# A change to a kernel

A Trainium2 kernel in Tile. Each change is traced through the code before it is run; then its result is given, and at the end why.

## The inputs

From the reference program:

~~~python
D_MODEL = 1024
BATCH = 1
SEQ = 256
DEPTH = 2
BRANCH_W = 512
N_BRANCH = 3
D_FF = 2816
MACARON_W = 0.5
EPS = 1e-6
NEG_INF = -1e30
GM_GROUPS = 4
GM_CH = BRANCH_W // GM_GROUPS
GM_CHUNK = 128
NSA_HEADS = 8
NSA_KV_GROUPS = 2
NSA_HPG = NSA_HEADS // NSA_KV_GROUPS
HEAD_DIM = 64
ROT_DIM = HEAD_DIM // 4
ROPE_THETA = 500000.0
CMP_BLOCK = 32
CMP_STRIDE = 16
CMP_HIDDEN = 2 * HEAD_DIM
SLC_BLOCK = 64
SLC_TOPK = 16
WINDOW = 512
NSA_QCHUNK = 64
FORCE_SCORE = 1e4
CONV_W = 3
A_COLS = 2 * BRANCH_W
Q_COLS = NSA_HEADS * HEAD_DIM
KV_COLS = 6 * NSA_KV_GROUPS * HEAD_DIM
NG_COLS = 3 * NSA_HEADS
C_COLS = 3 * BRANCH_W
IN_COLS = A_COLS + Q_COLS + KV_COLS + NG_COLS + C_COLS
IN_SPLITS = (A_COLS, A_COLS + Q_COLS, A_COLS + Q_COLS + KV_COLS,
             A_COLS + Q_COLS + KV_COLS + NG_COLS)
kernel_name = "hybrid_gmlp_nsa_shortconv_macaron"
_first_inputs = setup_inputs
_narrow_inputs = setup_inputs
~~~

The reference program's inputs, by name, type and shape:

~~~text
x: float32 [1, 256, 1024]
c: float32 [1, 1024]
mod_w: float32 [2, 1024, 9216]
mod_b: float32 [2, 9216]
norm_g: float32 [2, 6, 1024]
ffn_w13: float32 [2, 2, 1024, 5632]
ffn_w2: float32 [2, 2, 2816, 1024]
w_in: float32 [2, 1024, 3864]
gm_ln_g: float32 [2, 512]
gm_ln_b: float32 [2, 512]
gm_ws: float32 [2, 4, 128, 128]
gm_bs: float32 [2, 4, 128]
cmp_pe: float32 [2, 2, 32, 64]
cmp_w1: float32 [2, 2, 2048, 128]
cmp_w2: float32 [2, 2, 128, 64]
conv_w: float32 [2, 3, 512]
w_branch: float32 [2, 3, 512, 1024]
w_gate: float32 [2, 1024, 3072]
w_out: float32 [2, 1024, 1024]
~~~

## The kernel

This version passes the check below. Parts that the changes do not touch are left out, as marked.

~~~python
from collections import deque
from contextlib import ExitStack
import concourse.bass as bass
import concourse.tile as tile
from concourse import mybir
from concourse._compat import with_exitstack
from concourse.masks import make_identity
F32 = mybir.dt.float32
F32R = mybir.dt.float32r
BF16 = mybir.dt.bfloat16
AF = mybir.ActivationFunctionType
ALU = mybir.AluOpType
AX = mybir.AxisListType
PSUM = bass.MemoryType.PSUM
L = 2
S = 256
D = 1024
FF = 2816
P = 128
NT = 2
NCH = FF // 256
EPS = 1e-6
NEG = -1e30
GELU_C = 0.035677408136300125
GELU_K = 22.363860002236387
RAW_BUFS = 3
UNIT_BUFS = 8
HOLD_CH = 4
HOLD_END = 2
OUT_END = 4
OUT_AT = 3
S4 = 14
F1 = 3
F2 = (5, 6)
LAG = 2
PEND_AT = 4
MSTEP0 = (0, 1, 2, 4, 1, 2, 1, 2)
MSTEP = (2, 2, 1, 1, 1, 1, 1, 1, 1)
AFTER = (0, 0, 2, 3, 4, 5, 6, 6)
N0 = 4
S2 = 9
MIX_STEP = (2, 1, 1, 1, 0, 0, 0, 0, 1, 2, 2, 2)
N_PAIRS = L * (2 * 33 + 40 + 36)
def consts():
# ... lines 45 to 47 left out
    inv = (1.0 / (500000.0 ** (np.arange(0, 16, 2, dtype=np.float32) / 16.0))).astype(np.float32)
    ang = (pos[:, None] * inv[None, :]).astype(np.float32)
    cos, sin = np.cos(ang).astype(np.float32), np.sin(ang).astype(np.float32)
    cos16 = np.concatenate([cos, cos], 1).reshape(NT, P, 16).transpose(1, 0, 2)
    sin16 = np.concatenate([sin, sin], 1).reshape(NT, P, 16).transpose(1, 0, 2)
    q = np.arange(P)
    diag = np.where(q[None, :] <= q[:, None], 0.0, NEG).astype(np.float32)
    t = np.arange(S).reshape(NT, P).T
    end = np.arange(15) * 16 + 31
    ok = end[None, None, :] <= t[:, :, None]
    cbias = np.where(ok, 0.0, NEG).astype(np.float32)
    cone = ok.astype(np.float32)
    o["rope"] = np.concatenate([cos16.reshape(P, 32), sin16.reshape(P, 32)], 1)
    own = (np.arange(P)[:, None] // 15 == np.arange(8)[None, :]).astype(np.float32)
    o["mask"] = np.concatenate([diag, cbias.reshape(P, 30), cone.reshape(P, 30), own], 1)
    return o
@with_exitstack
def trunk(ctx: ExitStack, tc: tile.TileContext, order, x_in, c_in, wst, smalls, gmws, ng_rows, modb, lnrows, rope_c, mask_c, out):
    nc = tc.nc
    E = ctx.enter_context
    cp = E(tc.tile_pool(name="cp", bufs=1))
    rawp = E(tc.tile_pool(name="rawp", bufs=RAW_BUFS))
    wp = E(tc.tile_pool(name="wp", bufs=UNIT_BUFS))
    sp = E(tc.tile_pool(name="sp", bufs=1))
    ps_y = E(tc.tile_pool(name="ps_y", bufs=4, space=PSUM))
    ps_m = E(tc.tile_pool(name="ps_m", bufs=2, space=PSUM))
    ps_t = E(tc.tile_pool(name="ps_t", bufs=2, space=PSUM))
    V, A, G, T = nc.vector, nc.scalar, nc.gpsimd, nc.tensor
    def s4(name, shape=(P, NT, 512), dt=F32):
        return sp.tile(list(shape), dt, name=name, tag="s4", bufs=S4)
    def s2(name, shape=(P, NT, 256), dt=F32):
        return sp.tile(list(shape), dt, name=name, tag="s2", bufs=S2)
    def yt_tile(name, shape, dt=F32R):
        return sp.tile(list(shape), dt, name=name, tag="s4", bufs=S4)
    def sm(name, shape, bufs=4):
        return sp.tile(list(shape), F32, name=name, tag=name, bufs=bufs)
    def y_tile(name, n=2):
        return [ps_y.tile([P, 512], F32, name=name, tag="y") for _ in range(n)]
    def m_tile(name):
        return ps_m.tile([P, 512], F32, name=name, tag="m")
    def t_tile(name):
        return ps_t.tile([P, 512], F32, name=name, tag="t")
    sizes = [("cT", 8), ("ngT", L * 3 * 8), ("mbT", L * 6 * 8), ("conv", L * 12), ("pe", L * 32), ("bs", L * 4), ("cw2", L * 256)]
    tot = sum(n for _, n in sizes)
    sml = cp.tile([P, tot], F32, name="sml")
    early = 8 + L * 3 * 8 + L * 6 * 8
    crow1 = s4("crow1", (1, D))
    nc.sync.dma_start(crow1, c_in)
    nc.sync.dma_start(sml[:, :early], smalls[:, :early])
    view, at = {}, 0
    for n, w in sizes:
        view[n] = sml[:, at : at + w]
        at += w
    x_t = [cp.tile([P, D], F32, name=f"x{t}") for t in range(NT)]
    rope = cp.tile([P, 2, NT, 16], F32, name="rope")
    mask = cp.tile([P, 196], F32, name="mask")
    ident = cp.tile([P, P], F32, name="ident")
    make_identity(nc, ident)
    ones_r = cp.tile([P, P], F32R, name="ones_r")
    G.memset(ones_r.bitcast(F32), 1.0)
    mhalf = cp.tile([P, 16], F32, name="mhalf")
    G.memset(mhalf, -0.5)
    kcB = cp.tile([P, 2, 30], F32, name="kcB")
    G.memset(kcB, 0.0)
    cact = cp.tile([P, 8], F32, name="cact")
    cth = cp.tile([P, 8], F32, name="cth")
    A.activation(cth, view["cT"], AF.Tanh, scale=0.5)
    V.scalar_tensor_tensor(out=cact, in0=cth, scalar=1.0, in1=view["cT"], op0=ALU.add, op1=ALU.mult)
    V.tensor_scalar(cact, cact, 0.5, None, op0=ALU.mult)
    crow2 = s4("crow2", (1, D))
    A.activation(crow2, crow1, AF.Tanh, scale=0.5)
    V.scalar_tensor_tensor(out=crow2, in0=crow2, scalar=1.0, in1=crow1, op0=ALU.add, op1=ALU.mult)
    V.tensor_scalar(crow2, crow2, 0.5, None, op0=ALU.mult)
    crow = cp.tile([P, D], F32, name="crow")
    for h in range(2):
        pt = t_tile("crow")
        T.matmul(pt, lhsT=ones_r[0:1].bitcast(F32), rhs=crow2[:, h * 512 : (h + 1) * 512], start=True, stop=True)
        A.activation(crow[:, h * 512 : (h + 1) * 512], pt, AF.Copy)
    def load(desc, cols=2048):
        i = len(order)
        order.append(desc)
        raw = rawp.tile([P, 2048], F32, name="raw", tag="raw")
        nc.sync.dma_start(raw[:, :cols], wst[i, :, :cols])
        return raw
    def units(desc, width=1024):
        raw = load(desc, 2 * width)
        res = []
        for u in range(2):
            hi = wp.tile([P, 1024], F32R, name="hi", tag="hi")
            lo = wp.tile([P, 1024], F32R, name="lo", tag="lo")
            src = raw[:, u * width : (u + 1) * width]
            A.activation(hi[:, :width], src, AF.Copy)
            V.tensor_tensor(lo[:, :width], src, hi[:, :width].bitcast(F32), ALU.subtract)
            res.append((hi, lo))
        return res
    def mm3(o, xh, xl, wh, wl, start, stop):
        T.matmul(o, lhsT=xh, rhs=wh, start=start, stop=False)
        T.matmul(o, lhsT=xh, rhs=wl, start=False, stop=False)
        T.matmul(o, lhsT=xl, rhs=wh, start=False, stop=stop)
    def rows(ap2, n):
        return bass.AP(tensor=ap2.tensor, offset=ap2.offset, ap=[[0, P], [1, n]])
    mods = {}
    def mod_cols(l, i):
        raw_c = cp.tile([P, 8, 2], F32, name="mraw", tag="mraw", bufs=2)
        o = cp.tile([P, 8, 2], F32, name="mcol", tag="mcol", bufs=2)
        mods[(l, i)] = o
        mb = view["mbT"][:, (l * 3 + i) * 16 : (l * 3 + i + 1) * 16].rearrange("p (j k) -> p k j", j=2)
        for k in range(8):
# ... lines 156 to 161 left out
            if k < 7:
                yield
        if not (l == 0 and i == 0):
            V.tensor_tensor(o, raw_c, mb, ALU.add)
            V.scalar_tensor_tensor(out=o[:, :, 1], in0=o[:, :, 1], scalar=1.0, in1=view["ngT"][:, (l * 3 + i) * 8 : (l * 3 + i + 1) * 8], op0=ALU.add, op1=ALU.mult)
        yield
    def mod_gate(l, i):
        acc = s4("acc", (P, D))
        G.memset(acc, 0.0)
        G.dma_start(acc[0:1, :], modb[l, 3 * i + 2])
        for h in range(4):
# ... lines 173 to 176 left out
            if h < 3:
                yield
        o = cp.tile([P, D], F32, name="gate", tag="gate", bufs=1)
        nc.sync.dma_start(o, rows(ng_rows[l, i], D))
        ah, al = s4("ah", (P, D), F32R), s4("al", (P, D), F32R)
        A.activation(ah, acc, AF.Copy)
        V.tensor_tensor(al, acc, ah.bitcast(F32), ALU.subtract)
        yield
        for h in range(2):
            pt = t_tile("modg")
            hs = slice(h * 512, (h + 1) * 512)
            T.matmul(pt, lhsT=ones_r, rhs=ah[:, hs], start=True, stop=False)
            T.matmul(pt, lhsT=ones_r, rhs=al[:, hs], start=False, stop=True)
            V.scalar_tensor_tensor(out=o[:, hs], in0=pt, scalar=1.0 if i == 1 else 0.5, in1=o[:, hs], op0=ALU.mult, op1=ALU.mult)
        mods[(l, i, "g")] = o
        yield
    jobs = deque()
    def mod_step(n=1):
        for _ in range(n):
            while jobs:
                try:
                    next(jobs[0])
                    break
                except StopIteration:
                    jobs.popleft()
    def mod_all():
        while jobs:
            mod_step()
    def rstd(name, ss, n):
        v = sm(name + "v", [P, 2])
        V.tensor_scalar(v[:, 0:1], ss[:, 0:1], 1.0 / n, EPS, op0=ALU.mult, op1=ALU.add)
        V.scalar_tensor_tensor(out=v[:, 1:2], in0=ss[:, 1:2], scalar=1.0 / n, in1=v[:, 0:1], op0=ALU.mult, op1=ALU.add)
        r = sm(name + "r", [P, 1])
        G.tensor_tensor(r, v[:, 1:2], mhalf[:, 0:1], ALU.pow)
        return r
    def square(src, ss):
        j = cp.tile([P, 512], BF16, name="junk", tag="junk", bufs=2)
        A.activation(j, src, AF.Square, accum_out=ss)
    halves = [slice(0, 512), slice(512, 1024)]
    def post(t, y, g):
        ss = sm("ssy", [P, 2])
        u = s4("u", (P, D))
        for i, h in enumerate(halves):
            square(y[i], ss[:, i : i + 1])
            if i == 0:
                V.tensor_tensor(u[:, h], y[i], g[:, h], ALU.mult)
        r = rstd("ry", ss, D)
        V.tensor_tensor(u[:, h], y[i], g[:, h], ALU.mult)
        for h in halves:
            V.scalar_tensor_tensor(out=x_t[t][:, h], in0=u[:, h], scalar=r, in1=x_t[t][:, h], op0=ALU.mult, op1=ALU.add)
    def norm(t):
        ss = sm("ssx", [P, 2])
        for i, h in enumerate(halves):
            square(x_t[t][:, h], ss[:, i : i + 1])
        r = rstd("rx", ss, D)
        xn = s4("xn", (P, D))
        for h in halves:
            V.tensor_scalar(xn[:, h], x_t[t][:, h], r, None, op0=ALU.mult)
        return xn
    def modulate(t, xn, hT, mc):
        h32 = s4("h32", (P, 8, P))
        for hh in range(2):
            pt = t_tile("xT")
            for i in range(4):
                k = 4 * hh + i
                T.transpose(out=pt[:, i * P : (i + 1) * P], in_=xn[:, k * P : (k + 1) * P], identity=ident)
            for i in range(4):
                k = 4 * hh + i
# ... lines 245 to 252 left out
    def hT_tiles():
        return [cp.tile([P, 8, S], F32R, name=f"hT{i}", tag=f"hT{i}", bufs=1) for i in range(2)]
    def proj_steps(o, t, hT, us, width, kpu=2):
        n = len(us) * kpu
        for k in range(n):
            hi, lo = us[k // kpu]
            c = (k % kpu) * width
            ts = slice(t * P, (t + 1) * P)
            mm3(o, hT[0][:, k, ts], hT[1][:, k, ts], hi[:, c : c + width], lo[:, c : c + width], k == 0, k == n - 1)
            yield
    def proj(*args):
        for _ in proj_steps(*args):
            pass
# ... lines 266 to 285 left out
    def first_two(ps, us, widths, hT, pend):
        for t in range(NT):
            for i in range(2):
                for k, _ in enumerate(proj_steps(ps(i, t), t, hT, us[i], widths[i])):
                    if t == 0 and i == 1 and k == PEND_AT:
                        pend()
    def ffn(l, f, hT, pend, nxt):
        hid = {}
        def chunk_units(j):
            return units(("w13", l, f, j, 0)) + units(("w13", l, f, j, 1))
        def gate_t(t, pm, st):
            if t == 0:
                st["h"] = s2("ht")
            h = st["h"][:, t]
            A.activation(h, pm[:, :256], AF.Tanh, scale=0.5)
            V.scalar_tensor_tensor(out=h, in0=h, scalar=1.0, in1=pm[:, :256], op0=ALU.add, op1=ALU.mult)
            V.tensor_tensor(h, h, pm[:, 256:], ALU.mult)
        def chunk_end(j):
            pt = t_tile("hT")
            for t in range(NT):
                for k in range(2):
                    T.transpose(out=pt[:, k * S + t * P : k * S + (t + 1) * P], in_=st[j]["h"][:, t, k * P : (k + 1) * P], identity=ident)
            o = s4("hid", (P, 2, 512), F32R)
            A.activation(o[:, 0], pt, AF.Copy, scale=0.5)
            V.scalar_tensor_tensor(out=o[:, 1], in0=pt, scalar=0.5, in1=o[:, 0].bitcast(F32), op0=ALU.mult, op1=ALU.subtract)
            hid[j] = o
        y = [None, None]
        w2 = {}
        def down_t(js, t):
            if js[0] == 0:
                y[t] = y_tile("yf")
            for n, ns in enumerate(halves):
                for j in js:
                    for k in range(2):
                        kt = 2 * j + k
                        hi, lo = w2[j][k]
                        c = slice(k * S + t * P, k * S + (t + 1) * P)
                        mm3(y[t][n], hid[j][:, 0, c], hid[j][:, 1, c], hi[:, ns], lo[:, ns], kt == 0, kt == 2 * NCH - 1)
        def down(j):
            w2[j] = units(("w2", l, f, j))
            for t in range(NT):
                down_t([j], t)
# ... lines 328 to 365 left out
        def ps(i, t):
            if (i, t) == (0, 1):
                gate_t(0, pms[0, 0], st[0])
            if (i, t) == (1, 1):
                gate_t(0, pms[1, 0], st[1])
            pms[i, t] = m_tile("gu")
            return pms[i, t]
# ... lines 373 to 400 left out
        def held(t, part):
            if part == 0:
                down_t([first_held], t)
                if t == 0:
                    chunk_end(NCH - 1)
                for j in range(first_held + 1, NCH - HOLD_END):
                    down_t([j], t)
            else:
                down_t(range(NCH - HOLD_END, NCH), t)
        return finish(held, y, mods[(l, 2 * f, "g")], nxt)
    def transposed(src, name):
        for h in range(2):
            pt = t_tile(name)
            for i in range(2):
                for t in range(NT):
                    T.transpose(out=pt[:, i * S + t * P : i * S + (t + 1) * P], in_=src[:, t, (2 * h + i) * P : (2 * h + i + 1) * P], identity=ident)
            yield h, pt.rearrange("p (a b) -> p a b", a=2)
    def mixing(l, hT, pend, nxt):
        def in_units(lo_c, n):
            return units(("in", l, ((lo_c, n),), 0)) + units(("in", l, ((lo_c, n),), 1))
        def chunk_steps(evac, us, name, width=512, src=None, kpu=2, ts=range(NT)):
            for t, o in zip(ts, y_tile(name, len(ts))):
                yield from proj_steps(o[:, :width], t, src or hT, us, width, kpu)
                evac(t, o)
        def gelu2(o, xx, p):
            A.activation(p, xx, AF.Square)
            V.scalar_tensor_tensor(out=p, in0=p, scalar=GELU_K, in1=xx, op0=ALU.add, op1=ALU.mult)
            A.activation(p, p, AF.Tanh, scale=GELU_C)
            V.scalar_tensor_tensor(out=o, in0=p, scalar=1.0, in1=xx, op0=ALU.add, op1=ALU.mult)
        KV = 1024 + 512
# ... lines 431 to 434 left out
        cB = (kv[1], kv[3], kv[5])
        merged, rest = [None, None], []
        def bulk():
            def run(us, name, evac, hooks, **kw):
                for k, _ in enumerate(chunk_steps(evac, us, name, **kw)):
                    if k in hooks:
                        hooks[k]()
                    yield
            h2 = s4("h2")
            yield from run(in_units(C0 + 512, 512), "cg", lambda t, p: A.activation(h2[:, t], p, AF.Copy), {})
            yield from run(in_units(C0 + 1024, 512), "xt", lambda t, p: V.tensor_tensor(h2[:, t], h2[:, t], p, ALU.mult), {})
            mod_step(MIX_STEP[4])
            h2T, cv = s4("h2T", (P, 4, S)), s4("cv", (P, 4, S))
            def conv():
                for h, pt in transposed(h2, "h2t"):
                    A.activation(h2T[:, 2 * h : 2 * h + 2], pt, AF.Copy)
                for k in range(4):
                    w = [view["conv"][:, (l * 4 + k) * 3 + i : (l * 4 + k) * 3 + i + 1] for i in range(3)]
                    V.tensor_scalar(cv[:, k], h2T[:, k], w[2], None, op0=ALU.mult)
                    V.scalar_tensor_tensor(out=cv[:, k, 1:], in0=h2T[:, k, : S - 1], scalar=w[1], in1=cv[:, k, 1:], op0=ALU.mult, op1=ALU.add)
                    V.scalar_tensor_tensor(out=cv[:, k, 2:], in0=h2T[:, k, : S - 2], scalar=w[0], in1=cv[:, k, 2:], op0=ALU.mult, op1=ALU.add)
            bg = s4("bg")
            yield from run(in_units(C0, 512), "bg", lambda t, p: A.activation(bg[:, t], p, AF.Copy), {6: conv})
            yT[2] = [s4("yTc", (P, 4, S), F32R) for _ in range(2)]
            def gated():
                for h, pt in transposed(bg, "bgt"):
                    hs = slice(2 * h, 2 * h + 2)
                    V.tensor_tensor(cv[:, hs], cv[:, hs], pt, ALU.mult)
                    A.activation(yT[2][0][:, hs], cv[:, hs], AF.Copy)
                    V.tensor_tensor(yT[2][1][:, hs], cv[:, hs], yT[2][0][:, hs].bitcast(F32), ALU.subtract)
            mod_step(MIX_STEP[5])
            ws = s2("ws", (P, 4, P))
            nc.sync.dma_start(ws, gmws[l])
            G.affine_select(out=ws, in_=ws, pattern=[[0, 4], [1, P]], compare_op=ALU.is_ge, fill=0.0, base=0, channel_multiplier=-1)
            wsh, wsl = s2("wsh", (P, 4, P), F32R), s2("wsl", (P, 4, P), F32R)
            A.activation(wsh, ws, AF.Copy)
            V.tensor_tensor(wsl, ws, wsh.bitcast(F32), ALU.subtract)
            ln = s4("ln", (P, 2, 512))
            nc.sync.dma_start(ln.rearrange("p a b -> p (a b)"), rows(lnrows[l], 1024))
            v2, vh, vl = s4("v2"), s4("vh", dt=F32R), s4("vl", dt=F32R)
            def normed(t, p):
                o = v2[:, t]
                gelu2(o, p, o)
                st, mv = sm("bst", [P, 6], bufs=2), sm("mv", [P, 2], bufs=2)
                V.bn_stats(out=st, in_=o)
                V.bn_aggr(out=mv, in_=st)
                vr = sm("lnr", [P, 1], bufs=2)
                V.tensor_scalar(vr, mv[:, 1:2], 0.25, EPS, op0=ALU.mult, op1=ALU.add)
                G.tensor_tensor(vr, vr, mhalf[:, 0:1], ALU.pow)
                V.tensor_scalar(vr, vr, 0.5, None, op0=ALU.mult)
                V.tensor_scalar(o, o, mv[:, 0:1], vr, op0=ALU.subtract, op1=ALU.mult)
                V.tensor_tensor(o, o, ln[:, 0], ALU.mult)
                V.tensor_tensor(o, o, ln[:, 1], ALU.add)
                A.activation(vh[:, t], o, AF.Copy)
                V.tensor_tensor(vl[:, t], o, vh[:, t].bitcast(F32), ALU.subtract)
            yield from run(in_units(512, 512), "v", normed, {6: gated})
            mod_step(MIX_STEP[6])
            u2, gp = s4("u2"), s4("gp")
            yield from run(in_units(0, 512), "u", lambda t, p: gelu2(u2[:, t], p, gp[:, t]), {})
            mod_step(MIX_STEP[7])
            ya = s4("ya")
            yT[0] = [s4("yTa", (P, 4, S), F32R) for _ in range(2)]
            def spatial():
                sv = [p.rearrange("p (b n c) -> p b n c", b=2, n=2)[:, i] for p in y_tile("sv") for i in range(2)]
                for g in range(4):
                    gs = slice(g * P, (g + 1) * P)
                    mm3(sv[g], wsh[:, g], wsl[:, g], vh[:, :, gs], vl[:, :, gs], True, True)
                for g in range(4):
                    gs = slice(g * P, (g + 1) * P)
                    V.scalar_tensor_tensor(out=ya[:, :, gs], in0=sv[g], scalar=view["bs"][:, l * 4 + g : l * 4 + g + 1], in1=u2[:, :, gs], op0=ALU.add, op1=ALU.mult)
            def spatial_t():
                for h, pt in transposed(ya, "yat"):
                    hs = slice(2 * h, 2 * h + 2)
                    A.activation(yT[0][0][:, hs], pt, AF.Copy, scale=0.5)
                    V.scalar_tensor_tensor(out=yT[0][1][:, hs], in0=pt, scalar=0.5, in1=yT[0][0][:, hs].bitcast(F32), op0=ALU.mult, op1=ALU.subtract)
            def gate(b, n, hooks):
                th = s4("th")
                us = units(("gate", l, b, n, 0)) + units(("gate", l, b, n, 1))
                yield from run(us, "gt", lambda t, p: A.activation(th[:, t], p, AF.Tanh, scale=0.5), hooks)
                return th
            def branch(b, n, th, first, hooks, ts=range(NT)):
                if first:
                    merged[n] = th
                def add(t, p):
                    V.scalar_tensor_tensor(out=th[:, t], in0=th[:, t], scalar=1.0, in1=p, op0=ALU.add, op1=ALU.mult)
                    if not first:
                        V.tensor_tensor(merged[n][:, t], merged[n][:, t], th[:, t], ALU.add)
                us = units(("br", l, b, n))
                yield from run(us, "br", add, hooks, src=yT[b], ts=ts)
                if len(ts) < NT:
                    rest.append(chunk_steps(add, us, "br", src=yT[b], ts=(1,)))
            th = yield from gate(2, 0, {10: spatial})
            yield from branch(2, 0, th, True, {4: spatial_t})
            mod_step(MIX_STEP[8])
            for i, (b, n) in enumerate(((2, 1), (0, 0), (0, 1))):
                th = yield from gate(b, n, {})
                yield from branch(b, n, th, b == 2, {})
                mod_step(MIX_STEP[9 + i])
            ths = []
            for n in range(2):
                th = yield from gate(1, n, {})
                ths.append(th)
            mod_all()
            yield "b"
            yield from branch(1, 0, ths[0], False, {})
            yield from branch(1, 1, ths[1], False, {1: lambda: merged_t(0, 0), 3: lambda: merged_t(0, 1)}, (0,))
        fg = bulk()
        at_b = []
        def fill(n):
            for _ in range(n):
                if at_b:
                    return
                if next(fg) == "b":
                    at_b.append(1)
        uA = units(("in", l, cA, 0), 816) + units(("in", l, cA, 1), 816)
        uq = in_units(1024, 512)
        p_a, p_q = y_tile("kva"), y_tile("q")
        first_two(lambda i, t: (p_a, p_q)[i][t][:, : (408, 512)[i]], (uA, uq), (408, 512), hT, pend)
        mod_step(MIX_STEP[0])
        def twice(o, src, n):
            A.activation(o, src.rearrange("p (b d) -> p b d", d=64).unsqueeze(2).to_broadcast([P, n, 2, 64]), AF.Copy)
        krot = s4("krot", (P, NT, 4, 2, 64))
        kvc = s4("kvc", (P, NT, 4, 2, 64))
        sg = sm("sg", [P, NT, 8, 3], bufs=1)
        for t in range(NT):
            twice(krot[:, t], p_a[t][:, 0:256], 4)
            twice(kvc[:, t, 0:2], p_a[t][:, 256:384], 2)
            A.activation(sg[:, t].rearrange("p h b -> p (h b)"), p_a[t][:, 384:408], AF.Tanh, scale=0.5)
        V.tensor_scalar(sg, sg, 0.5, 0.5, op0=ALU.mult, op1=ALU.add)
        qraw = s4("qraw", (P, NT, 8, 64))
        for t in range(NT):
            A.activation(qraw[:, t].rearrange("p h d -> p (h d)"), p_q[t], AF.Copy)
        uB = units(("in", l, cB, 0), 768) + units(("in", l, cB, 1), 768)
        qT = s4("qT", (P, 4, S))
        kTh, kTl = s4("kTh", (P, 4, S), F32R), s4("kTl", (P, 4, S), F32R)
        kc2 = s4("kc2", (P, 4, S))
        G.memset(kTl[64:128].bitcast(F32), 0.0)
        def query_t():
            for h, pt in transposed(qraw.rearrange("p t h d -> p t (h d)"), "qt"):
                A.activation(qT[:, 2 * h : 2 * h + 2], pt, AF.Copy)
        def rotate(buf):
            mc, ms = s2("mc", (P, NT, 8, 16)), s2("ms", (P, NT, 8, 16))
            cs = [rope[:, i].unsqueeze(2).to_broadcast([P, NT, 8, 16]) for i in range(2)]
            V.tensor_tensor(mc, buf[:, :, :, 0:16], cs[0], ALU.mult)
            V.tensor_tensor(ms, buf[:, :, :, 0:16], cs[1], ALU.mult)
            V.tensor_tensor(buf[:, :, :, 0:8], mc[:, :, :, 0:8], ms[:, :, :, 8:16], ALU.subtract)
            V.tensor_tensor(buf[:, :, :, 8:16], mc[:, :, :, 8:16], ms[:, :, :, 0:8], ALU.add)
        def key_t(src, h):
            pt = t_tile("kt")
            p3 = pt.rearrange("p (a b) -> p a b", a=2)
            for i in range(2):
                for t in range(NT):
                    T.transpose(out=p3[:, i, t * P : (t + 1) * P], in_=src[:, t, 2 * h + i].rearrange("p a d -> p (a d)"), identity=ident)
            hs = slice(2 * h, 2 * h + 2)
            if src is krot:
                A.activation(kTh[:, hs], p3, AF.Copy)
                V.tensor_tensor(kTl[0:64, hs], p3[0:64], kTh[0:64, hs].bitcast(F32), ALU.subtract)
            else:
                A.activation(kc2[0:64, hs], p3[0:64], AF.Copy)
                A.activation(kc2[64:128, hs, 0 : S - 1], p3[64:128, :, 1:S], AF.Copy)
        def split_q(t):
            qhl = s4("qhl", (P, 8, 2, 64), F32R)
            A.activation(qhl[:, :, 0], qraw[:, t], AF.Copy)
            V.tensor_tensor(qhl[:, :, 1], qraw[:, t], qhl[:, :, 0].bitcast(F32), ALU.subtract)
            return qhl
        def query_hl(qhl):
            o = s4("qhT", (P, 8, P), F32R)
            for h in range(2):
                pt = t_tile("qht")
                for i in range(4):
                    T.transpose(out=pt[:, i * P : (i + 1) * P], in_=qhl[:, 4 * h + i].rearrange("p a d -> p (a d)").bitcast(F32), identity=ident)
                A.activation(o[:, 4 * h : 4 * h + 4].rearrange("p h q -> p (h q)"), pt, AF.Copy)
            return o
        vd = s4("vd", (P, NT, 4, 2, 64), F32R)
        def keys(t, p):
            twice(kvc[:, t, 2:4], p[:, 0:128], 2)
            pv = p[:, 128:384].rearrange("p (n d) -> p n d", n=4)
            A.activation(vd[:, t, :, 0], pv, AF.Copy)
            V.tensor_tensor(vd[:, t, :, 1], pv, vd[:, t, :, 0].bitcast(F32), ALU.subtract)
        rotate(krot.rearrange("p t h i d -> p t (h i) d"))
        for k, _ in enumerate(chunk_steps(keys, uB, "kvb", 384)):
            if k == 3:
                query_t()
                rotate(qraw)
                mod_step(MIX_STEP[1])
            if k == 6:
                key_t(kvc, 0)
            if k == 9:
                key_t(krot, 0)
                mod_step(MIX_STEP[2])
            if k == 12:
                key_t(krot, 1)
        mod_step(MIX_STEP[3])
        qhl = split_q(0)
        w1s = [load(("cw1", l, kind)) for kind in range(2)]
        fill(F1)
        key_t(kvc, 1)
        qhT = [query_hl(qhl), None]
        vc = sp.tile([120, 2, 64], F32R, name="vc", tag="vc", bufs=1)
        hid = []
        for kind in range(2):
            w1 = w1s[kind]
            blk = s2("blk", (P, 16, 2, 15))
            src = kc2[:, 2 * kind]
            src = bass.AP(tensor=src.tensor, offset=src.offset, ap=[src.ap[0], [2, 16], [S, 2], [16, 15]])
            pe = view["pe"][:, (l * 2 + kind) * 16 : (l * 2 + kind + 1) * 16]
            pe = pe.unsqueeze(2).unsqueeze(3).to_broadcast([P, 16, 2, 15])
            V.tensor_tensor(blk, src, pe, ALU.add)
            if kind == 1:
                fill(F1)
            ph = m_tile("ph")
            for k in range(16):
                T.matmul(ph[:30, :P], lhsT=blk[:, k].rearrange("p g n -> p (g n)"), rhs=w1[:, k * P : (k + 1) * P], start=k == 0, stop=k == 15)
            gg, g2 = sm("cgp", [30, P], bufs=1), sm("cg2", [30, P], bufs=2)
            gelu2(g2, ph[:30, :P], gg)
            hid.append(g2)
        qhl = split_q(1)
        fill(F1)
        h30 = []
        for g2 in hid:
            pg = t_tile("pg")
            T.transpose(out=pg[:, :30], in_=g2, identity=ident[:30, :30])
            x = sm("h30", [P, 30], bufs=2)
            A.activation(x, pg[:, :30], AF.Copy)
            h30.append(x)
        fill(F1)
        w2 = [view["cw2"][:, (l * 2 + kind) * P : (l * 2 + kind + 1) * P] for kind in range(2)]
        po = t_tile("po")
        T.matmul(po[:, :30], lhsT=w2[0], rhs=h30[0], start=True, stop=True)
        for i in range(2):
            rs = slice(64 * i, 64 * i + 64)
            A.activation(kcB[rs, :, 15 * i : 15 * i + 15], po[rs, :30].rearrange("p (g n) -> p g n", g=2), AF.Copy, scale=0.5)
        h120 = s2("h120", (P, 2, 4, 15))
        A.activation(h120, h30[1].rearrange("p (g n) -> p g n", g=2).unsqueeze(2).to_broadcast([P, 2, 4, 15]), AF.Copy)
        po = t_tile("po")
        T.matmul(po[0:120, :64], lhsT=h120.rearrange("p g h n -> p (g h n)"), rhs=w2[1][:, :64], start=True, stop=True)
        A.activation(vc[:, 0], po[0:120, :64], AF.Copy, scale=0.5)
        V.scalar_tensor_tensor(out=vc[:, 1], in0=po[0:120, :64], scalar=0.5, in1=vc[:, 0].bitcast(F32), op0=ALU.mult, op1=ALU.subtract)
        fill(F1)
        pcv = m_tile("pc")[:, :240].rearrange("p (t h n) -> p t h n", t=NT, h=8)
        for t in range(NT):
            for hp in range(4):
                T.matmul(pcv[:, t, 2 * hp : 2 * hp + 2].rearrange("p h n -> p (h n)"), lhsT=qT[:, hp, t * P : (t + 1) * P], rhs=kcB[:, hp // 2], start=True, stop=True)
        pc = sm("pcs", [P, NT, 8, 15], bufs=1)
        cbias = mask[:, 128:158].rearrange("p (t n) -> p t n", t=NT)
        cone = mask[:, 158:188].rearrange("p (t n) -> p t n", t=NT)
        for t in range(NT):
            V.scalar_tensor_tensor(out=pc[:, t], in0=pcv[:, t], scalar=0.125, in1=cbias[:, t : t + 1].to_broadcast([P, 8, 15]), op0=ALU.mult, op1=ALU.add)
        cmx = sm("cmx", [P, NT, 8], bufs=1)
        V.tensor_reduce(cmx, pc, axis=AX.X, op=ALU.max)
        V.tensor_tensor(pc, pc, cmx.unsqueeze(3).to_broadcast([P, NT, 8, 15]), ALU.subtract)
        A.activation(pc, pc, AF.Exp)
        csum = sm("csum", [P, NT, 8], bufs=1)
        V.tensor_reduce(csum, pc, axis=AX.X, op=ALU.add)
        V.tensor_tensor(pc, pc, cone.unsqueeze(2).to_broadcast([P, NT, 8, 15]), ALU.mult)
# ... lines 690 to 692 left out
        yT[1] = [s4("yTb", (P, 4, S), F32R) for _ in range(2)]
        khv = kTh.rearrange("p (b g) n -> p b g n", b=2)
        klv = kTl.rearrange("p (b g) n -> p b g n", b=2)
        pcs, pTs, prs = {}, {}, {}
        def scores(t, h):
            g, nk = h // 4, (t + 1) * P
            sc = m_tile("sc")[:, : 2 * nk].rearrange("p (b n) -> p b n", b=2)
            T.matmul(sc, lhsT=qhT[t][:, h], rhs=khv[:, :, g, :nk], start=True, stop=False)
            T.matmul(sc, lhsT=qhT[t][:, h], rhs=klv[:, :, g, :nk], start=False, stop=True)
            dg = sc[:, :, t * P : nk]
            V.tensor_tensor(dg, dg, mask[:, 0:128].unsqueeze(1).to_broadcast([P, 2, P]), ALU.add)
            mx, nsum = sm("mx", [P, 2]), sm("nsum", [P, 2])
            V.tensor_reduce(mx, sc, axis=AX.X, op=ALU.max)
            V.tensor_scalar(mx, mx, -0.125, None, op0=ALU.mult)
            pr = s2("pr", (P, 2, nk))
            for br in range(2):
                A.activation(pr[:, br], sc[:, br], AF.Exp, scale=0.125, bias=mx[:, br : br + 1], accum_out=nsum[:, br : br + 1])
            V.reciprocal(nsum, nsum)
            V.tensor_tensor(nsum, nsum, sg[:, t, h, 1:3], ALU.mult)
            V.tensor_scalar(pr[:, 0], pr[:, 0], nsum[:, 0:1], None, op0=ALU.mult)
            A.activation(pr[:, 1], pr[:, 1], AF.Copy, scale=nsum[:, 1:2])
            prs[t, h] = pr
        def weights_t(t, h):
            nk = (t + 1) * P
            if h % 2 == 0:
                pTs[t, h // 2] = [s4("pT", (P, 2 * (t + 1), 2, P), F32R) for _ in range(2)]
            pT = pTs[t, h // 2]
            tp = t_tile("pt")
            prf = prs.pop((t, h)).rearrange("p b n -> p (b n)")
            for n in range(2 * (t + 1)):
                T.transpose(out=tp[:, n * P : (n + 1) * P], in_=prf[:, n * P : (n + 1) * P], identity=ident)
            src = tp[:, : 2 * nk].rearrange("p (n q) -> p n q", q=P)
            A.activation(pT[0][:, :, h % 2], src, AF.Copy)
            V.tensor_tensor(pT[1][:, :, h % 2], src, pT[0][:, :, h % 2].bitcast(F32), ALU.subtract)
        def cmp_t(t):
            tp = t_tile("pct")[0:120, :P]
            T.transpose(out=tp, in_=pc[:, t].rearrange("p h n -> p (h n)"), identity=ident)
            w = s2("cw", (P, 2, P), F32R)[0:120]
            A.activation(w[:, 0], tp, AF.Copy)
            V.tensor_tensor(w[:, 1], tp, w[:, 0].bitcast(F32), ALU.subtract)
            own = mask[0:120, 188:196].unsqueeze(2).to_broadcast([120, 8, P])
            o = [s4("pcw", (P, 8, P), F32R)[0:120] for _ in range(2)]
            for i, x in enumerate(o):
                V.tensor_tensor(x, w[:, i].bitcast(F32).unsqueeze(1).to_broadcast([120, 8, P]), own, ALU.mult)
            pcs[t] = o
        def values(t, hp):
            g, nb = hp // 2, t + 1
            po = m_tile("pv")[:, :256]
            hs = slice(2 * hp, 2 * hp + 2)
            pT = pTs.pop((t, hp))
            pairs = [(vc, [x[:, hs].rearrange("p h q -> p (h q)") for x in pcs[t]])]
            for n in range(2 * nb):
                br, kt = n // nb, n % nb
                pairs.append((vd[:, kt, 2 * br + g], [x[:, n].rearrange("p h q -> p (h q)") for x in pT]))
            for n, (v, (ph, pl)) in enumerate(pairs):
                if n > 0:
                    T.matmul(po[0:64], lhsT=v[:, 0], rhs=pl, start=False, stop=False)
                T.matmul(po, lhsT=v.rearrange("p a d -> p (a d)"), rhs=ph, start=n == 0, stop=n == 2 * nb)
                if n == 0:
                    T.matmul(po[0:64], lhsT=v[:, 0], rhs=pl, start=False, stop=False)
            ts = slice(t * P, (t + 1) * P)
            hi, lo = [x[:, hp, ts] for x in yT[1]]
            od = sm("od", [P, P], bufs=2)
            A.activation(hi[0:64], po[0:64, 0:P], AF.Copy)
            A.activation(od[64:128], po[0:64, P:256], AF.Copy)
            A.activation(od[0:64], po[64:128, 0:P], AF.Copy)
            A.activation(hi[64:128], od[64:128], AF.Copy)
            V.tensor_tensor(lo[0:64], po[0:64, 0:P], hi[0:64].bitcast(F32), ALU.subtract)
            V.tensor_tensor(lo[64:128], od[64:128], hi[64:128].bitcast(F32), ALU.subtract)
            V.tensor_tensor(lo[0:64], lo[0:64].bitcast(F32), od[0:64], ALU.add)
            V.tensor_tensor(lo[64:128], lo[64:128].bitcast(F32), po[64:128, P:256], ALU.add)
        heads = [(t, h) for t in range(NT) for h in range(8)]
        for i in range(len(heads) + 4):
            if i < len(heads):
                t, h = heads[i]
                scores(t, h)
                fill(F2[t])
                if h == 0:
                    cmp_t(t)
                if (t, h) == (0, 4):
                    qhT[1] = query_hl(qhl)
            if 0 <= i - LAG < len(heads):
                weights_t(*heads[i - LAG])
                fill(F2[heads[i - LAG][0]])
            j = i - LAG - 1
            if 0 <= j < len(heads) and heads[j][1] % 2 == 1:
                values(heads[j][0], heads[j][1] // 2)
        fill(1000)
        mT = [[yt_tile("mT", [P, 4, S]) for _ in range(2)] for _ in range(2)]
        def merged_t(n, t):
            pt = t_tile("mt")
            for i in range(4):
                T.transpose(out=pt[:, i * P : (i + 1) * P], in_=merged[n][:, t, i * P : (i + 1) * P], identity=ident)
            pv = pt.rearrange("p (a b) -> p a b", a=4)
            hi, lo = [x[:, :, t * P : (t + 1) * P] for x in mT[n]]
            A.activation(hi, pv, AF.Copy, scale=0.5)
            V.scalar_tensor_tensor(out=lo, in0=pv, scalar=0.5, in1=hi.bitcast(F32), op0=ALU.mult, op1=ALU.subtract)
        for _ in fg:
            pass
        wo = []
        for h in range(4):
            wo += units(("out", l, h))
        y = [y_tile("yo"), None]
        def out_steps(t, ks):
            ts = slice(t * P, (t + 1) * P)
            for n, ns in enumerate(halves):
                for k in ks:
                    hi, lo = mT[k // 4]
                    mm3(y[t][n], hi[:, k % 4, ts], lo[:, k % 4, ts], wo[k][0][:, ns], wo[k][1][:, ns], k == 0, k == 7)
        def down(t, part):
# ... lines 803 to 815 left out
            else:
                out_steps(1, range(OUT_END, 8))
        return finish(down, y, mods[(l, 1, "g")], nxt)
    for t in range(NT):
        nc.sync.dma_start(x_t[t], x_in[0, t * P : (t + 1) * P, :])
    jobs.append(mod_cols(0, 0))
    hT, pend = hT_tiles(), None
    for l in range(L):
        if l > 0:
# ... lines 825 to 831 left out
        hT, pend = mixing(l, hT, pend, (l, 2))
        jobs.append(mod_gate(l, 2))
        if l + 1 < L:
            jobs.append(mod_cols(l + 1, 0))
        hT, pend = ffn(l, 1, hT, pend, (l + 1, 0) if l + 1 < L else None)
def pack(inp, order):
    import numpy as np
    st = np.zeros((N_PAIRS, P, 2048), np.float32)
    def put(i, blocks):
        at = 0
        for b in blocks:
            st[i, :, at : at + b.shape[1]] = b
            at += b.shape[1]
    def kt(w, k):
        return w[k * P : (k + 1) * P]
    for i, d in enumerate(order):
        kind, l = d[0], d[1]
        if kind == "w13":
            w, j = inp["ffn_w13"][l, d[2]], d[3]
            cols = [(256 * j, 256), (FF + 256 * j, 256)]
            put(i, [kt(w, k)[:, c : c + n] for k in range(4 * d[4], 4 * d[4] + 4) for c, n in cols])
        elif kind == "w2":
            put(i, [kt(inp["ffn_w2"][l, d[2]], 2 * d[3] + k) for k in range(2)])
        elif kind == "in":
            w = inp["w_in"][l]
            put(i, [kt(w, k)[:, c : c + n] for k in range(4 * d[3], 4 * d[3] + 4) for c, n in d[2]])
        elif kind == "gate":
            w, c = inp["w_gate"][l], D * d[2] + 512 * d[3]
            put(i, [kt(w, k)[:, c : c + 512] for k in range(4 * d[4], 4 * d[4] + 4)])
        elif kind == "br":
            put(i, [kt(inp["w_branch"][l, d[2]], k)[:, 512 * d[3] : 512 * d[3] + 512] for k in range(4)])
        elif kind == "out":
            put(i, [kt(inp["w_out"][l], 2 * d[2] + k) for k in range(2)])
        elif kind == "cw1":
            put(i, [kt(inp["cmp_w1"][l, d[2]], k) for k in range(16)])
        elif kind == "mod":
            put(i, [kt(inp["mod_w"][l], 2 * d[3] + k)[:, D * d[2] : D * d[2] + D] for k in range(2)])
        else:
            w = inp["mod_w"][l]
            put(i, [w[:, D * (3 * d[2] + j) + P * d[3] : D * (3 * d[2] + j) + P * d[3] + P].T for j in range(2)])
    return st
def kernel(**inputs):
    import numpy as np
    import concourse.bacc as _bacc
    from concourse.bass_utils import run_bass_kernel_spmd as _run
    inp = {k: np.ascontiguousarray(v) for k, v in inputs.items()}
    arrays = {"x_dram": inp["x"], "c_dram": inp["c"]}
# ... lines 879 to 897 left out
    aps = {k: nc.dram_tensor(k, a.shape, F32, kind="ExternalInput").ap() for k, a in arrays.items()}
    wst = nc.dram_tensor("w_dram", (N_PAIRS, P, 2048), F32, kind="ExternalInput").ap()
    out = nc.dram_tensor("out_0_dram", (1, S, D), F32, kind="ExternalOutput").ap()
    order = []
    with tile.TileContext(nc) as tc:
        trunk(tc, order, aps["x_dram"], aps["c_dram"], wst, aps["smalls_dram"], aps["gmws_dram"], aps["ng_dram"], aps["modb_dram"], aps["ln_dram"], aps["rope_dram"], aps["mask_dram"], out)
    assert len(order) == N_PAIRS
# ... lines 905 to 908 left out
~~~

## The check

Each version is built for the chip and then run in the instruction-level simulator with its race detector on. The run must end, and the outputs must be finite and agree with the reference within bounds. A version can fail by a data race, a semaphore race, a deadlock, NaN or inf, wrong values, a read of memory that it has not written, or a refusal by the build. The simulator fills memory that was never written with NaN and refuses most reads of bytes that still belong to an earlier tile. Tile gives a tile its slot at its first write; tiles of one tag take their slots in the order in which the code first writes them, while other ready work may be reordered; a deadlock over slots is found when the kernel is built. The race detector takes semaphore waits and drains, with what follows from them, as order. Queue order serves between TensorE's matmuls and transposes, except in the row-tile case below; on another engine it does not order a compute instruction's write after an earlier compute instruction's read, whatever the distance. It also counts as data races, when nothing orders them, two engines on one PSUM bank and 32-partition quadrant, reads included; two matmuls from different row tiles of one tiling mode into one bank and quadrant; and two Pool instructions in which different Q7 cores both read or both write the same 16 partitions, the cores being counted from each operand's start partition. A wait on an engine's compute instruction covers its earlier compute instructions. Most reads of SBUF or PSUM bytes last written under another tensor's name are refused, padding included.

## Change 1, to the kernel above

~~~diff
--- before.py
+++ after.py
@@ -109,6 +109,8 @@
     G.memset(mhalf, -0.5)
     kcB = cp.tile([P, 2, 30], F32, name="kcB")
     G.memset(kcB, 0.0)
+    cg = cp.tile([96, P], F32, name="cg")
+    G.memset(cg, 0.0)
     cact = cp.tile([P, 8], F32, name="cact")
     cth = cp.tile([P, 8], F32, name="cth")
     A.activation(cth, view["cT"], AF.Tanh, scale=0.5)
@@ -523,8 +525,8 @@
                 yield from run(us, "br", add, hooks, src=yT[b], ts=ts)
                 if len(ts) < NT:
                     rest.append(chunk_steps(add, us, "br", src=yT[b], ts=(1,)))
-            th = yield from gate(2, 0, {10: spatial})
-            yield from branch(2, 0, th, True, {4: spatial_t})
+            th = yield from gate(2, 0, {13: spatial})
+            yield from branch(2, 0, th, True, {6: spatial_t})
             mod_step(MIX_STEP[8])
             for i, (b, n) in enumerate(((2, 1), (0, 0), (0, 1))):
                 th = yield from gate(b, n, {})
@@ -568,7 +570,6 @@
         qT = s4("qT", (P, 4, S))
         kTh, kTl = s4("kTh", (P, 4, S), F32R), s4("kTl", (P, 4, S), F32R)
         kc2 = s4("kc2", (P, 4, S))
-        G.memset(kTl[64:128].bitcast(F32), 0.0)
         def query_t():
             for h, pt in transposed(qraw.rearrange("p t h d -> p t (h d)"), "qt"):
                 A.activation(qT[:, 2 * h : 2 * h + 2], pt, AF.Copy)
@@ -588,22 +589,21 @@
             hs = slice(2 * h, 2 * h + 2)
             if src is krot:
                 A.activation(kTh[:, hs], p3, AF.Copy)
-                V.tensor_tensor(kTl[0:64, hs], p3[0:64], kTh[0:64, hs].bitcast(F32), ALU.subtract)
+                V.tensor_tensor(kTl[:, hs], p3, kTh[:, hs].bitcast(F32), ALU.subtract)
             else:
                 A.activation(kc2[0:64, hs], p3[0:64], AF.Copy)
                 A.activation(kc2[64:128, hs, 0 : S - 1], p3[64:128, :, 1:S], AF.Copy)
-        def split_q(t):
-            qhl = s4("qhl", (P, 8, 2, 64), F32R)
-            A.activation(qhl[:, :, 0], qraw[:, t], AF.Copy)
-            V.tensor_tensor(qhl[:, :, 1], qraw[:, t], qhl[:, :, 0].bitcast(F32), ALU.subtract)
-            return qhl
-        def query_hl(qhl):
+        def query_hl(t):
             o = s4("qhT", (P, 8, P), F32R)
-            for h in range(2):
-                pt = t_tile("qht")
-                for i in range(4):
-                    T.transpose(out=pt[:, i * P : (i + 1) * P], in_=qhl[:, 4 * h + i].rearrange("p a d -> p (a d)").bitcast(F32), identity=ident)
-                A.activation(o[:, 4 * h : 4 * h + 4].rearrange("p h q -> p (h q)"), pt, AF.Copy)
+            pt = t_tile("qht")
+            for i in range(4):
+                T.transpose(out=pt[:, i * P : (i + 1) * P], in_=qraw[:, t, 2 * i : 2 * i + 2].rearrange("p a d -> p (a d)"), identity=ident)
+            pv = pt.rearrange("p (a q) -> p a q", a=4)
+            ov = o.rearrange("p (a i) q -> p a i q", i=2)
+            for i in range(2):
+                r, s = slice(64 * i, 64 * i + 64), slice(64 - 64 * i, 128 - 64 * i)
+                A.activation(ov[r, :, i], pv[r], AF.Copy)
+                V.tensor_tensor(ov[s, :, i], pv[r], ov[r, :, i].bitcast(F32), ALU.subtract)
             return o
         vd = s4("vd", (P, NT, 4, 2, 64), F32R)
         def keys(t, p):
@@ -625,38 +625,38 @@
             if k == 12:
                 key_t(krot, 1)
         mod_step(MIX_STEP[3])
-        qhl = split_q(0)
         w1s = [load(("cw1", l, kind)) for kind in range(2)]
         fill(F1)
         key_t(kvc, 1)
-        qhT = [query_hl(qhl), None]
+        qhT = [query_hl(0), None]
         vc = sp.tile([120, 2, 64], F32R, name="vc", tag="vc", bufs=1)
-        hid = []
+        blks = []
         for kind in range(2):
-            w1 = w1s[kind]
-            blk = s2("blk", (P, 16, 2, 15))
+            blk = s2("blk", (P, 16, 32))
+            G.memset(blk[:, :, 30:32], 0.0)
             src = kc2[:, 2 * kind]
             src = bass.AP(tensor=src.tensor, offset=src.offset, ap=[src.ap[0], [2, 16], [S, 2], [16, 15]])
             pe = view["pe"][:, (l * 2 + kind) * 16 : (l * 2 + kind + 1) * 16]
             pe = pe.unsqueeze(2).unsqueeze(3).to_broadcast([P, 16, 2, 15])
-            V.tensor_tensor(blk, src, pe, ALU.add)
-            if kind == 1:
-                fill(F1)
-            ph = m_tile("ph")
-            for k in range(16):
-                T.matmul(ph[:30, :P], lhsT=blk[:, k].rearrange("p g n -> p (g n)"), rhs=w1[:, k * P : (k + 1) * P], start=k == 0, stop=k == 15)
-            gg, g2 = sm("cgp", [30, P], bufs=1), sm("cg2", [30, P], bufs=2)
-            gelu2(g2, ph[:30, :P], gg)
-            hid.append(g2)
-        qhl = split_q(1)
+            V.tensor_tensor(blk[:, :, 0:30].rearrange("p k (g n) -> p k g n", g=2), src, pe, ALU.add)
+            blks.append(blk)
+            fill(F1)
+        ph = m_tile("ph")
+        for k in range(0, 16, 2):
+            for j in range(4):
+                c = k + j % 2
+                T.matmul(ph[32 * j : 32 * j + 32, :P], lhsT=blks[j // 2][:, c], rhs=w1s[j // 2][:, c * P : (c + 1) * P], start=k == 0, stop=k == 14, tile_position=(0, 32 * j), skip_group_check=True)
+        odd = sm("cgp", [96, P], bufs=1)
+        for r in (0, 64):
+            A.activation(odd[r : r + 32], ph[r + 32 : r + 64, :P], AF.Copy)
+            V.tensor_tensor(cg[r : r + 32], ph[r : r + 32, :P], odd[r : r + 32], ALU.add)
+        gelu2(cg, cg, odd)
         fill(F1)
-        h30 = []
-        for g2 in hid:
-            pg = t_tile("pg")
-            T.transpose(out=pg[:, :30], in_=g2, identity=ident[:30, :30])
-            x = sm("h30", [P, 30], bufs=2)
-            A.activation(x, pg[:, :30], AF.Copy)
-            h30.append(x)
+        pg = t_tile("pg")
+        T.transpose(out=pg[:, :96], in_=cg, identity=ident[:96, :96])
+        h96 = sm("h30", [P, 96], bufs=1)
+        A.activation(h96, pg[:, :96], AF.Copy)
+        h30 = [h96[:, 0:30], h96[:, 64:94]]
         fill(F1)
         w2 = [view["cw2"][:, (l * 2 + kind) * P : (l * 2 + kind + 1) * P] for kind in range(2)]
         po = t_tile("po")
@@ -770,7 +770,7 @@
                 if h == 0:
                     cmp_t(t)
                 if (t, h) == (0, 4):
-                    qhT[1] = query_hl(qhl)
+                    qhT[1] = query_hl(1)
             if 0 <= i - LAG < len(heads):
                 weights_t(*heads[i - LAG])
                 fill(F2[heads[i - LAG][0]])
~~~

### Trace

1. Hunks in order.
- New `cg` [96, P] F32 in `cp`, zeroed by `G.memset`.
- Hooks move: `spatial` 10→13, `spatial_t` 4→6; tags y, t, s4.
- `G.memset(kTl[64:128]...)` removed.
- `key_t`: the subtract now writes all 128 partitions of `kTl`.
- `split_q` removed; `query_hl(t)` transposes `qraw` into one t tile and builds `qhT` with cross-partition writes.
- `qhl = split_q(0)` removed; `query_hl(0)`.
- Compress block: `blk` becomes (P,16,32) with a memset of columns 30:32; one `ph` bank with four column tiles; `odd` (tag cgp, [96,P]); `gelu2(cg, cg, odd)`; one transpose; `h96` (tag h30).
- `query_hl(1)` at head (0,4).

2. Hooks. `gate` has 4 units with kpu 2, so 8 steps per t and indices 0..15; index 13 fires. `branch` has 2 units, 4 steps per t, indices 0..7; index 6 fires. Slots of tag y (4): at index 13 the t=0 gate tile was evacuated before index 8, and t=1 holds one slot. `spatial` takes two more, so three or four are live. `spatial_t` still follows `spatial`, and outside `spatial_t`, `yT[0]` is first read in `branch(0, 0, ...)`, later in the code.

3. `kTl` after the memset is removed. `key_t(krot, 0)` writes `kTl[:, 0:2]` and `key_t(krot, 1)` writes `kTl[:, 2:4]`. Each covers 128 partitions and 256 columns, since `p3` is fully written for t = 0, 1. Both come before `scores`, so every byte of `kTl` has a writer. The order of memset before reader is lost, and the subtract now provides it.

4. Score values. `twice` duplicates each key, so `kTh` rows 0:64 and 64:128 both hold kh, and `kTl` now holds kl on both halves. With `qhT` = [qh; ql], the first matmul gives qh·kh + ql·kh. The second gave qh·kl and now gives qh·kl + ql·kl. The sum is (qh+ql)·(kh+kl), which is the full product. For odd heads the halves are swapped, [ql; qh]; this works because both halves of `kTl` are now filled.

5. `query_hl` layout. Transpose i takes heads 2i, 2i+1 (128 columns) into `pt[:, i*128:(i+1)*128]`; partitions 0:64 are head 2i and 64:128 are head 2i+1. `ov[p, a, i]` is `o[:, 2a+i]`. For i=0, r=0:64 and s=64:128: hi goes to `ov[0:64,:,0]`, lo to `ov[64:128,:,0]`. For i=1, r=64:128 and s=0:64: the mirror. All of `o` is written. The subtract has one PSUM input and one SBUF input, both starting at r, so the two-SBUF-input quadrant rule does not apply. The output starts at partition 64 or 0, a quadrant start. `rotate(qraw)` runs at k == 3, before either call, so the rotated query is read as before. ScalarE and VectorE share the bank of `pt`, which is one tile, and Tile serialises them.

6. s4 pressure. Before, `qraw` died at the second `split_q`, and a `qhl` lived until (0,4). Now `qraw` lives until (0,4) and no `qhl` exists. The live count is equal or lower at every point.

7. `blk`. Size is 16×32×4 = 2048 B, equal to the s2 default of 2×256×4. Columns 30:32 come from the Pool memset and 0:30 from the VectorE add, so `blks[..][:, c]` is fully written. Both `blk` tiles and both `w1s` raw tiles are now live until the matmuls. Could `fill` deadlock on rawp (3 slots)? Two are held, and the third cycles: each `units` raw is freed by its ScalarE copy and VectorE subtract. The old code already held both across `fill(F1)`; now they are held over two more fills, 9 steps from the start of `bulk`. In those steps `in_units(C0 + 512, 512)` takes 4 of the 8 wp slots, and `uB` is finished. No further load starts before step 17, so the slots suffice.

8. The `ph` matmuls. At k=0: j=0 uses c=0, kind 0, partitions 0:32; j=1 uses c=1, kind 0, 32:64; j=2 uses c=0, kind 1, 64:96; j=3 uses c=1, kind 1, 96:128. At k=8, c is 8, 9, 8, 9. At k=14, c is 14, 15, 14, 15 with stop. Even chunks land in quadrants 0 and 2, odd chunks in 1 and 3. Does a `start` at k=0 clear another group's bits? The Trainium skill, page "PSUM — Partial Sum Buffer", states that the first matmul clears bits only on the quadrants it writes, and that groups in different quadrants of one bank are independent. All four use row position 0, so no row-tile conflict arises, and the column position `32 * j` equals the output's start partition. The four sums are right.

9. The add. For r=0, `odd[0:32]` takes `ph[32:64]` and `cg[0:32]` = `ph[0:32]` + `odd[0:32]`. For r=64, `odd[64:96]` takes `ph[96:128]` and `cg[64:96]` = `ph[64:96]` + `odd[64:96]`. Rows 30, 31, 94 and 95 are zero from the zero columns. `cg[32:64]` holds the memset zeros, under the name `cg`.

10. Is `odd[32:64]` read unwritten? `gelu2(cg, cg, odd)` begins with `A.activation(p, xx, AF.Square)`, which writes all 96 partitions of `odd` from `cg` before any read of `p`. The last line writes `o` = `cg` elementwise in place from `xx` = `cg`, over an identical range; `xx` is untouched until then. For rows 32:64, x=0 gives p=0, tanh 0 = 0 and (0+1)·0 = 0, so zeros survive into layer 1. The two SBUF inputs both start at partition 0. In layer 1 the write to `cg` follows the layer 0 transpose read as a tracked write-after-read on the same tile.

11. Transpose and readers. `pg[:, :96]` is [128, 96] from `cg` [96,128] with `ident[:96, :96]`, all fp32. `h96` columns 0:30 are kind 0 and columns 64:94 are kind 1, ordered (g n), which matches the old `h30[0]` and `h30[1]`. The offset of column 64 is 256 B, element aligned. `h120` rearranges a contiguous 30-column slice.

12. Pool neighbours. The `cg` memset follows the `kcB` memset; both start at partition 0, so core k writes partitions 16k..16k+15 in both. The `blk` memsets also start at partition 0. The removed `kTl[64:128]` memset was the one Pool write here with a shifted start.

13. Space per partition. `cg` adds 512 B. Tag cg2 (2×512 B) goes. cgp stays at 512 B. h30 goes from 2×120 B to 384 B. The net change is a decrease. PSUM tags keep their counts. The pool use in `ffn`, `finish` and `mod_gate` is partly left out; only the printed allocations are counted.

14. Weighing. No fault follows from the printed lines. The riskiest new access is the four interleaved groups in `ph`, closed by `ph[32 * j : 32 * j + 32, :P]`, one quadrant each. Next is `odd[32:64]`, closed by the Square write. The forecast is a pass.

Verdict before the run: it passes the check (chance of passing: 82 in 100).

### Result

The version passed the check. It also gave the right result on a Trainium2 chip.

## Why change 1 passed

A near version deadlocked:

~~~text
DeadlockException: Deadlock detected!
Tile gate_4493 (needed by I-4494, InstDMACopy from kernel.py::182) is waiting for a slot of tag 'gate' (without tag= or offset=, a tile's tag is its name) of pool 'cp' (bufs=1); all of that tag's slots are held by gate_2002.
Tile ya_2812 (needed by I-2937, InstTensorScalarPtr from kernel.py::506) is waiting for a slot of tag 's4' of pool 'sp' (bufs=14); all of that tag's slots are held by kTh_1917, kTl_1918, pT_2910, pT_2911, pcw_2906, pcw_2907, qhT_2543, th_2815, u2_2679, vd_1920, yTb_2251, yTb_2252, yTc_2492, yTc_2493.
[cut]
~~~

From that version to this one:

~~~diff
--- before.py
+++ after.py
@@ -526,5 +526,5 @@
                 if len(ts) < NT:
                     rest.append(chunk_steps(add, us, "br", src=yT[b], ts=(1,)))
-            th = yield from gate(2, 0, {15: spatial})
+            th = yield from gate(2, 0, {13: spatial})
             yield from branch(2, 0, th, True, {6: spatial_t})
             mod_step(MIX_STEP[8])
~~~

The place that decided the near version is tag `s4` (14 slots) at the first write of `ya` in `spatial`. The rule comes from the check's terms and the message, not a skill page: a tile gets its slot at first write, in code order within a tag.

The change raises the printed `fill(F1)` calls before the head loop from five to six, 18 steps. The head loop then adds 5, 5 and six times 10, reaching 88. The `fill(6)` after `scores(1, 0)` covers steps 89 to 94. Five chunks of 16 precede `gate(2, 0, ...)`, so hook 13 is step 94, the last before `cmp_t(1)` and `weights_t(0, 6)`. The old hook 10 was step 91, last of 86 to 91.

With `{15: spatial}` (step 96), two `pcw` and two `pT` tiles are written first. The message lists pcw_2906, pcw_2907, pT_2910 and pT_2911 among 14 holders, and ya_2812 waits as the fifteenth. The holder u2_2679 is freed only by the instructions that write `ya`. `{13: spatial}` puts `ya` ahead of those four and lets `u2` go.

The cut message does not name what blocks the `pT` pair; likely head 7's `weights_t`, behind work needing `ya`. The wait of gate_4493 is likely a consequence. Hook 14 would be step 95, by the count also after those four tiles; it was not run.

The trace in hindsight. A count of the printed steps shows one: step 6. Steps 3 to 5 and 8 to 10 decided values and written bytes, and the result agrees with them, on the chip too. The nearest risk was missed. Step 2 tested the moved hook against tag y only. Step 6 claimed "equal or lower at every point" from `qraw` and `qhl` alone, without the added `fill(F1)` that shifts `bulk` three steps against the head loop, so that claim was unsupported. In code order it is false: `bg`, first written at step 41, came after `weights_t(0, 1)` in the old code (steps 41 to 45) and now comes before it (steps 39 to 43), one more live `s4` tile at that point. Step 14 ranked `ph` as riskiest, while at most two hook positions separate this version from an `s4` deadlock. Step 13 could count only the printed allocations; the build settles space and slots.

To carry over. When a change adds a `fill` call or moves a hook in interleaved generators that share a slot tag, count the steps to find which first writes of that tag now precede the moved one. Then list the live tiles at that point against `bufs`.
